# A change to a kernel

A Trainium2 kernel in raw Bass. Each change is traced through the code before it is run; then its result is given, and at the end why.

## The inputs

From the reference program:

~~~python
D_MODEL = 2048
BATCH = 1
SEQ = 256
DEPTH = 1
CHUNK = 64
D_MIX = D_MODEL
N_GROUPS = 4
GROUP_W = D_MIX // N_GROUPS
HEAD_DIM = 64
A_HEADS = GROUP_W // HEAD_DIM
A_HEAD_DIM = HEAD_DIM
A_LORA_W = 64
A_LORA_A = 64
A_LORA_G = 128
A_GN_EPS = A_HEAD_DIM * 1e-5
B_HEADS = GROUP_W // HEAD_DIM
B_HEAD_DIM = HEAD_DIM
IDX_HEADS = 4
IDX_DIM = 64
TOPK_MAX = 256
Q_BLOCK = 128
C_HEADS = GROUP_W // HEAD_DIM
C_HEAD_DIM = HEAD_DIM
LEFT_CHUNKS = 8
REL_CLIP = 256
D_HEADS = GROUP_W // HEAD_DIM
D_KEY_DIM = HEAD_DIM // 2
D_VAL_DIM = HEAD_DIM
RET_GN_EPS = 1e-5
D_FF = 256 * ((8 * D_MODEL // 3 + 255) // 256)
CONV_W = 3
LN_EPS = 1e-5
DEEPNORM_ALPHA = (2 * DEPTH) ** 0.25
DEEPNORM_BETA = (8 * DEPTH) ** -0.25
A_SPLITS = (GROUP_W, GROUP_W, GROUP_W, A_LORA_W, A_LORA_A, A_LORA_G)
B_SPLITS = (GROUP_W, B_HEAD_DIM, B_HEAD_DIM, IDX_HEADS * IDX_DIM, IDX_DIM, IDX_HEADS)
C_SPLITS = (GROUP_W, GROUP_W, GROUP_W)
A_COLS = sum(A_SPLITS)
B_COLS = sum(B_SPLITS)
def setup_inputs(seed: int = 0) -> dict:
    key = jax.random.key(seed)
    ks = iter(jax.random.split(key, 32))
    nrm = lambda shape, scale: jax.random.normal(next(ks), shape, F32) * scale
    L = DEPTH
    return {
        'x': nrm((BATCH, SEQ, D_MODEL), 1.0),
        'c': nrm((BATCH, D_MODEL), 1.0),
        'w_mod': nrm((L, D_MODEL, 6 * D_MODEL), 0.2 * D_MODEL ** -0.5),
        'b_mod': nrm((L, 6 * D_MODEL), 0.01),
        'w_in': nrm((L, D_MODEL, N_IN), D_MODEL ** -0.5),
        'rwkv_mu': jax.random.uniform(next(ks), (L, A_COLS), F32),
        'rwkv_w0': jax.random.uniform(next(ks), (L, GROUP_W), F32, -6.0, 1.0),
        'rwkv_w2': nrm((L, A_LORA_W, GROUP_W), 0.1 * A_LORA_W ** -0.5),
        'rwkv_a0': nrm((L, GROUP_W), 0.1),
        'rwkv_a2': nrm((L, A_LORA_A, GROUP_W), 0.1 * A_LORA_A ** -0.5),
        'rwkv_g2': nrm((L, A_LORA_G, GROUP_W), A_LORA_G ** -0.5),
        'rwkv_kk': 0.85 + nrm((L, GROUP_W), 0.05),
        'rwkv_ka': 1.0 + nrm((L, GROUP_W), 0.05),
        'rwkv_rk': nrm((L, A_HEADS, A_HEAD_DIM), 0.1),
        'rwkv_ln_g': 1.0 + nrm((L, GROUP_W), 0.02),
        'rwkv_ln_b': nrm((L, GROUP_W), 0.02),
        'chunk_rel_bias': nrm((L, C_HEADS, 2 * REL_CLIP + 1), 0.1),
        'w_out': nrm((L, D_MIX, D_MODEL), DEEPNORM_BETA * D_MIX ** -0.5),
        'ln1_g': 1.0 + nrm((L, D_MODEL), 0.02),
        'ln1_b': nrm((L, D_MODEL), 0.02),
        'w_up': nrm((L, D_MODEL, 2 * D_FF), D_MODEL ** -0.5),
        'conv_w': nrm((L, CONV_W, D_FF), CONV_W ** -0.5),
        'conv_b': nrm((L, D_FF), 0.02),
        'w_down': nrm((L, D_FF, D_MODEL), DEEPNORM_BETA * D_FF ** -0.5),
        'ln2_g': 1.0 + nrm((L, D_MODEL), 0.02),
        'ln2_b': nrm((L, D_MODEL), 0.02),
    }
def setup_inputs(seed=0):
    import zlib
    import numpy as np
    out = dict(_drawn_inputs(seed))
    spreads = {}
    factors = {'b_mod': 3.5,
     'rwkv_w2': 8.0,
     'rwkv_a0': 8.0,
     'rwkv_a2': 8.0,
     'rwkv_kk': 8.0,
     'rwkv_ka': 7.767,
     'rwkv_ln_g': 25.128,
     'rwkv_ln_b': 26.469,
     'chunk_rel_bias': 41.836,
     'ln1_g': 2.714,
     'ln1_b': 2.771,
     'conv_b': 8.0,
     'ln2_g': 22.997,
     'ln2_b': 22.07}
    for name, (base, spread) in spreads.items():
        noise = np.random.default_rng([zlib.crc32(name.encode()), seed]).standard_normal(out[name].shape)
        drawn = base * np.exp(spread * noise) if base else spread * noise
        out[name] = jnp.asarray(drawn.astype(out[name].dtype))
    for name, factor in factors.items():
        out[name] = (out[name] * factor).astype(out[name].dtype)
    return out
~~~

## The kernel

This version passes the check below. Parts that the changes do not touch are left out, as marked.

~~~python
import concourse.bass as bass
from concourse import mybir
from contextlib import ExitStack
D, T, P = 2048, 256, 128
KT = D // P
CHUNK, HD = 64, 64
GW = 512
HEADS = GW // HD
D_FF = 256 * ((8 * D // 3 + 255) // 256)
FT = D_FF // P
A_COLS, B_COLS, C_COLS, D_COLS = 3 * GW + 256, GW + 2 * HD + 4 * 64 + 64 + 4, 3 * GW, 2 * 256 + 2 * GW
B0, C0, D0 = A_COLS, A_COLS + B_COLS, A_COLS + B_COLS + C_COLS
# ... lines 13 to 18 left out
RING = 4
AHEAD = 3
N_IN_BLOCKS, N_OUT_BLOCKS, N_UP, N_DOWN_BLOCKS = 12, 4, D_FF // 512, 4
CH_IN = KT // 2
CH_DOWN = FT // 2
N0_OUT = N_IN_BLOCKS * CH_IN
N0_UP = N0_OUT + N_OUT_BLOCKS * CH_IN
N0_DOWN = N0_UP + 2 * N_UP * CH_IN
N_ALL = N0_DOWN + N_DOWN_BLOCKS * CH_DOWN
MOD_W = 1024
MOD_PARTS = 6 * D // MOD_W
MODS_IN = (MOD_PARTS - 2) * KT
UP_MODS = 4
SH1, SC1, GT1, SH2, SC2, GT2 = (16 * i for i in range(6))
# ... lines 33 to 47 left out
FIRST_CHUNKS = CH_IN
# ... lines 49 to 51 left out
def chunk_at(n):
    b, j = divmod(n, CH_IN)
    q = CH_IN // 2
    return (n // q % 2, n % q + n // CH_IN * q) if b < 2 else (b, j)
DONE_IN = [CH_IN + CH_IN // 2] + [CH_IN * (b + 1) for b in range(1, N_IN_BLOCKS)]
EARLY = [11, 15]
# ... lines 58 to 77 left out
def mods_at(n, half):
# ... lines 79 to 84 left out
    return (2 if n == AT_FROM + 1 else 1) if AT_FROM <= n < N_IN_BLOCKS * CH_IN - 2 else 0
def mod_turns():
    turns, part, q = {}, 4, 4 * KT + MODS_BESIDE_H
    for k in range(2 * N_IN_BLOCKS * CH_IN):
# ... lines 89 to 94 left out
    assert part == 8 and q == MODS_IN, (part, q)
# ... lines 96 to 98 left out
def encoder_layer(nc, x, c, w_mod, b_mod, w_in, rwkv_mu, rwkv_w0, rwkv_w2, rwkv_a0, rwkv_a2, rwkv_g2,
# ... lines 100 to 103 left out
    ds = bass.ds
    base = (nc.sbuf_base + 63) // 64 * 64
    def sb(name, shape, off_kb, dt=f32):
        return nc.alloc_sbuf_tensor_at(name, shape, dt, offset=base + int(off_kb * 1024))
    RAW = sb("RAW", [P, RING, 2, 512], 0)
    WHI = sb("WHI", [P, RING, 2, 512], 16, f32r)
    WLO = sb("WLO", [P, RING, 2, 512], 32, f32r)
    HHI = sb("HHI", [P, KT, T], 48, f32r)
    HLO = sb("HLO", [P, KT, T], 64, f32r)
    LN2G, LN2B = sb("LN2G", [P, D], 48), sb("LN2B", [P, D], 56)
    GB2, DGM2, ZT2 = sb("GB2", [P, D], 64), sb("DGM2", [P, 4, 512], 168), sb("ZT2", [P, 512], 76)
    FHI = sb("FHI", [P, FT, T], 80, f32r)
    FLO = sb("FLO", [P, FT, T], 80 + FT, f32r)
    MODR = sb("MODR", [P, RING, MOD_W], 80)
    ACC = sb("ACC", [P, 2, MOD_W], 96)
    PA = sb("PA", [P, 14, T], 104)
    DQK, DV, DG = sb("DQK", [P, 4, T], 104), sb("DV", [P, 2, GW], 108), sb("DG", [P, 2, GW], 112)
    BQ, BK = sb("BQ", [P, 4, T], 118), sb("BK", [P, 2, T], 122)
    BQI, BVW = sb("BQI", [P, 2, T], 124), sb("BVW", [P, 2, 68], 126)
    CQ, CK, CV = sb("CQ", [P, 4, T], 127), sb("CK", [P, 4, T], 131), sb("CV", [P, 2, GW], 135)
    W2A2, G2 = sb("W2A2", [P, GW], 139), sb("G2", [P, GW], 141)
    LNAG, LNAB = sb("LNAG", [P, GW], 147), sb("LNAB", [P, GW], 173)
    AL = sb("AL", [P, UNITS, T], 143)
    EM, SIG = sb("EM", [P, 2, P], 149), sb("SIG", [P, UNITS, T], 168.25)
    KKN, TA = sb("KKN", [P, T], 150), sb("TA", [P, T], 151)
    CU, EP = sb("CU", [P, 2, 129], 152), sb("EP", [P, 2, 129], 153.0625)
    LT, DI, DT = sb("LT", [P, 4, P], 154.25), sb("DI", [P, 4, P], 156.25), sb("DT", [P, 4, P], 158.25)
    XI, ET = sb("XI", [P, 4, P], 160.25), sb("ET", [P, 4, P], 162.25)
    GTR, FTR = sb("GTR", [P, 4, P], 154.25), sb("FTR", [P, 4, P], 156.25)
    VTA = sb("VTA", [P, 2, GW], 164.25)
    YSU, YSQ = sb("YSU", [P, 2, P], 175), sb("YSQ", [P, 2, GW], 168.25)
    MST = sb("MST", [P, HD], 172.5)
    TB, RK = sb("TB", [P, 2, 2, P], 180), sb("RK", [P, T], 182)
    RH, SA = sb("RH", [P, P], 183), sb("SA", [P, P], 183.5)
    AR, BH, KH = sb("AR", [P, 2, 2, P], 184), sb("BH", [P, T], 186), sb("KH", [P, T], 187)
    RN, SQ = sb("RN", [P, 4, T], 188), sb("SQ", [P, 4, T], 154.25)
    PB, PTB = sb("PB", [P, 2, 384], 147), sb("PTB", [P, 2, 384], 150)
    SC, RL, SEL = sb("SC", [P, 384], 153), sb("RL", [P, 2, T], 154.5), sb("SEL", [P, 384], 156.5, bf16)
    STD, BIA = sb("STD", [P, 2, 384], 157.25), sb("BIA", [P, HEADS, T], 160.25)
    X0, X1 = sb("X0", [P, 2, D], 176), sb("X1", [P, 2, D], 176)
    YG = [sb(f"Y{g}", [P, 2, GW], 176 + 4 * i) for i, g in enumerate("ABCD")]
    YA, YD = YG[0], YG[3]
    XT, HTMP = sb("XT", [P, KT, T], 120), sb("HTMP", [P, 4, T], 172)
    XR, GB1 = sb("XR", [P, 2, D], 104), sb("GB1", [P, D], 120)
    DGM1, ZT1 = sb("DGM1", [P, 4, 512], 128), sb("ZT1", [P, 512], 136)
    LN1G, LN1B = sb("LN1G", [P, D], 80), sb("LN1B", [P, D], 88)
    ACC2, MODR2 = sb("ACC2", [P, 2, MOD_W], 144), sb("MODR2", [P, RING, MOD_W], 152)
    CFT = sb("CFT", [P, CF_W], 192)
    PCOL, BMC, MC = sb("PCOL", [P, 256], 198), sb("BMC", [P, 96], 199), sb("MC", [P, 96], 199.5)
    SM = sb("SM", [P, 224], 199.875)
    CBT = sb("CBT", [P, CB_W], 200.75, bf16)
    PROW = sb("PROW", [P, 3, P], 172)
    GF, SF = sb("GF", [P, 4, T], 194), sb("SF", [P, 4, T], 201)
    def cf(name, n=128):
        return CFT[:, CF[name]:CF[name] + n]
    def cb(name, n=128, i=0):
        return CBT[:, CB[name] + i * 128:CB[name] + i * 128 + n]
    def pc(name, i=0):
        return PCOL[:, PR[name] + i:PR[name] + i + 1]
    def bc(ap, shape):
        return ap.unsqueeze(len(shape) - 1).broadcast_to(shape)
    IDENT, ONES, HEADS2, FLIP = cf("ident"), cf("ones"), cf("heads2"), cf("flip")
    IDB = cb("ident")
    OMU, CC = SM[:, 0:14], SM[:, 16:32]
    KMID, NKMID, IMID = SM[:, 32:34], SM[:, 34:36], SM[:, 36:38]
    BON = SM[:, 40:56]
    NM, SUM, REC = SM[:, 56:72], SM[:, 72:104], SM[:, 104:120]
    S1, S2, RS = SM[:, 120:136], SM[:, 136:152], SM[:, 152:168]
    W4, T8, CSG, EPS = SM[:, 168:176], SM[:, 176:184], SM[:, 184:200], SM[:, 200:203]
    CCOL, CC4 = SM[:, 204:220], SM[:, 184:188]
    BST, MV = SM[:, 56:104], SM[:, 104:112]
    SCG, SHB, CONV = SM[:, 120:136], SM[:, 136:152], SM[:, 152:168]
    with ExitStack() as ctx:
        def sem(name):
            return ctx.enter_context(nc.semaphore(name))
        G = [ctx.enter_context(nc.psum_tensor(f"G{i}", [P, 512], f32)) for i in range(4)]
        M = [ctx.enter_context(nc.psum_tensor(f"M{i}", [P, 512], f32)) for i in range(4)]
        raw_in = [sem(f"raw_in{i}") for i in range(RING)]
        mod_in = [sem(f"mod_in{i}") for i in range(RING)]
        hi_done, lo_done = sem("hi_done"), sem("lo_done")
        w_used = sem("w_used")
        evac = [sem("evac_even"), sem("evac_odd")]
        mod_done, mod_sum, mod_col = sem("mod_done"), sem("mod_sum"), sem("mod_col")
        c_in, cf_in, x_in, prow_in = sem("c_in"), sem("cf_in"), sem("x_in"), sem("prow_in")
        late_in, lnp_in, ln2_in, bias_in = sem("late_in"), sem("lnp_in"), sem("ln2_in"), sem("bias_in")
        pcol_pe, pcol_done, silu_c = sem("pcol_pe"), sem("pcol_done"), sem("silu_c")
        xt_pe, xt_act = sem("xt_pe"), sem("xt_act")
        h_new, h_hi, h_lo = sem("h_new"), sem("h_hi"), sem("h_lo")
        mixed, gates = sem("mixed"), sem("gates")
# ... lines 193 to 204 left out
        ln_var, ln_std, zn_done, zn_pe = sem("ln_var"), sem("ln_std"), sem("zn_done"), sem("zn_pe")
        x1_done = sem("x1_done")
        conv_cp, g_pre, g_sig = sem("conv_cp"), sem("g_pre"), sem("g_sig")
        f_hi, f_lo = sem("f_hi"), sem("f_lo")
# ... lines 209 to 215 left out
        EV2 = [EV1[0] + 4 * N_UP, EV1[1] + 2 * N_UP]
        def raw_count(n):
            double = sum(1 for m in range(n % RING, n + 1, RING) if m // CH_IN in (3, 5))
# ... lines 219 to 230 left out
        def _(sp):
# ... lines 232 to 249 left out
            cols = [[(0, GW)], [(GW, GW)], [(2 * GW, GW)], [(3 * GW, 256), (bqi, 256)], [(B0, GW)],
# ... lines 251 to 256 left out
            for n in range(N0_OUT):
                b, j = chunk_at(n)
                if n == CH_IN + RING:
# ... lines 260 to 264 left out
                if n == 2 * CH_IN:
                    sp.wait_ge(h_lo, KT)
# ... lines 267 to 270 left out
                for c0, w in cols[b]:
# ... lines 272 to 276 left out
            with sp.Fori(0, N_OUT_BLOCKS) as b:
                for j in range(CH_IN):
                    sp.wait_ge(lo_done, b * CH_IN + (N0_OUT + j - RING + 1))
                    sp.dma_start(RAW[:, j % RING, :, :], wo[:, 2 * j:2 * j + 2, ds(b * 512, 512)])\
                      .then_inc(raw_in[j % RING], 16)
            with sp.Fori(0, N_UP) as i:
                for j in range(2 * CH_IN):
                    half, jj = divmod(j, CH_IN)
                    sp.wait_ge(lo_done, i * (2 * CH_IN) + (N0_UP + j - RING + 1))
                    sp.dma_start(RAW[:, j % RING, :, :],
                                 wu[:, 2 * jj:2 * jj + 2, ds(i * 512 + half * D_FF, 512)])\
# ... lines 288 to 295 left out
                    sp.wait_ge(w_used, N0_DOWN)
                    sp.dma_start(LN2G[:, :], ln2_g[0, :].partition_broadcast(P)).then_inc(ln2_in, 16)
                    sp.dma_start(LN2B[:, :], ln2_b[0, :].partition_broadcast(P)).then_inc(ln2_in, 16)
            ov = out.rearrange("a (t p) d -> (a p) t d", p=P)
            for n in range(4):
                t, cols = 1 - n // 2, slice(n % 2 * (D // 2), (n % 2 + 1) * (D // 2))
                sp.wait_ge(out_ready[t], n % 2 + 1)
                sp.dma_start(ov[:, t, cols], X1[:, t, cols]).then_inc(out_sent, 16)
            sp.wait_ge(out_sent, 64)
        @block.gpsimd
        def _(pool):
            pool.memset(CU[:, :, 0:1], 0.0).then_inc(zeroed, 1)
            pool.memset(EPS[:, 0:1], LN_EPS).then_inc(zeroed, 1)
            wm = w_mod[0].rearrange("(p t) n -> p t n", t=KT)
            for q in range(4 * KT):
                m, t = divmod(q, KT)
                if q >= RING:
                    pool.wait_ge(mod_done, q - RING + 1)
                pool.dma_start(MODR[:, t % RING, :], wm[:, t, part_at(m) * MOD_W:(part_at(m) + 1) * MOD_W])\
                    .then_inc(mod_in[t % RING], 16)
            def parts(first, last):
                with pool.Fori(first, last) as m:
                    for t in range(KT):
                        pool.wait_ge(mod_done, m * KT + (t - RING + 1))
                        pool.dma_start(MODR[:, t % RING, :], wm[:, t, ds(m * MOD_W, MOD_W)])\
                            .then_inc(mod_in[t % RING], 16)
            parts(4, MOD_PARTS - 2)
            pool.wait_ge(d_done, 1)
            pool.wait_ge(mod_done, MODS_IN)
            pool.memset(ACC2[:, :, :], 0.0).then_inc(zeroed, 1)
            xv = x.rearrange("a (t p) d -> (a p) t d", p=P)
            for t in range(2):
                pool.dma_start(XR[:, t, :], xv[:, t, :]).then_inc(lnp_in, 16)
            pool.dma_start(LN1G[:, :], ln1_g[0, :].partition_broadcast(P)).then_inc(lnp_in, 16)
            pool.dma_start(LN1B[:, :], ln1_b[0, :].partition_broadcast(P)).then_inc(lnp_in, 16)
            def last_parts(i, ks):
                for k in ks:
                    pool.wait_ge(mod_done, i * 8 + (MODS_IN + k - RING + 1))
                    row, m = i * 4 + k // 2, MOD_PARTS - 2 + k % 2
                    pool.dma_start(MODR2[:, k % RING:k % RING + 1, :], wm[:, ds(row, 1), m * MOD_W:(m + 1) * MOD_W])\
# ... lines 336 to 342 stand in the diff
                        .then_inc(x1_done, 1)
            for n, c0 in enumerate(range(0, D, 512)):
                for t in range(2):
                    pool.wait_ge(x1_done, 2 * n + t + 1)
                    pool.tensor_tensor(X1[:, t, c0:c0 + 512], X1[:, t, c0:c0 + 512], LN1B[:, c0:c0 + 512], ALU.add)\
                        .then_inc(x1_done, 1)
            last_parts(0, range(RING, 8))
            with pool.Fori(1, UP_MODS) as i:
                last_parts(i, range(8))
            for n in range(2):
                cols = slice(n * (D // 2), (n + 1) * (D // 2))
                pool.wait_ge(scaled, n + 1)
                pool.tensor_tensor(X1[:, 1, cols], X1[:, 1, cols], LN2B[:, cols], ALU.add).then_inc(out_ready[1], 1)
        @block.scalar
        def _(act):
            def split_hi(n):
                if n >= N_ALL:
                    return
                s = n % RING
                act.wait_ge(raw_in[s], raw_count(n))
                if n >= RING:
                    act.wait_ge(w_used, n - RING + 1)
                if n // CH_IN == 5:
                    for dst, src in dup_views(WHI, s):
                        ins = act.activation(dst, src, ACT.Copy)
                    ins.then_inc(hi_done, 1)
                else:
                    act.activation(WHI[:, s, :, :], RAW[:, s, :, :], ACT.Copy).then_inc(hi_done, 1)
            def split_hi_at(s, groups, n):
                act.wait_ge(raw_in[s], groups * 16 + (RAW_SHIFT + 16))
                act.wait_ge(w_used, n + (1 - RING))
                act.activation(WHI[:, s, :, :], RAW[:, s, :, :], ACT.Copy).then_inc(hi_done, 1)
            act.wait_ge(c_in, 16)
            act.activation(CSG, CCOL, ACT.Sigmoid).then_inc(silu_c, 1)
            for g, (dst, n) in enumerate([(PCOL[:, 0:122], 122), (PCOL[:, 128:248], 120), (BMC[:, :], 96)]):
                act.wait_ge(pcol_pe, g + 1)
                act.activation(dst, M[g][:, 0:n], ACT.Copy).then_inc(pcol_done, 1)
            for r in range(8):
                act.wait_ge(xt_pe, r + 1)
                act.activation(XT[:, 2 * r:2 * r + 2, :], G[r % 4][:, :], ACT.Copy).then_inc(xt_act, 1)
# ... lines 383 to 511 left out
            def norm_d(part, late=False):
                if part == 0 or late:
                    head_norm(part, YD[:, :, :], YSQ[:, :, :], slice(0, 16), UNITS + 1)
            due = None, None
            for n in range(FIRST_CHUNKS, N0_OUT):
                for half in range(2):
                    u, f = due
                    if f in (0, 1):
                        head_norm(f, YA[:, :, u * P:(u + 1) * P], YSU[:, :, :], slice(4 * u, 4 * u + 4), u + 1)
# ... lines 521 to 538 left out
                if n == 10 * CH_IN - 1:
# ... lines 540 to 560 left out
            for t in range(2):
                act.wait_ge(ln_var, t + 1)
                act.activation(MV[:, 4 * t + 2:4 * t + 3], MV[:, 4 * t + 1:4 * t + 2], ACT.Sqrt,
                               bias=EPS[:, 0:1]).then_inc(ln_std, 1)
            for kt in range(KT):
                act.wait_ge(h_new, KT + kt + 1)
                act.activation(HHI[:, kt, :], HTMP[:, kt % 4, :], ACT.Copy).then_inc(h_hi, 1)
                if kt in EARLY:
                    split_hi(N0_UP + AHEAD + EARLY.index(kt))
            def up_block(i, early=0):
                for j in range(2 * CH_IN):
                    if j >= early:
                        split_hi_at((j + AHEAD) % RING, i * (2 * CH_IN // RING) + (N0_UP + j + AHEAD) // RING,
                                    i * (2 * CH_IN) + (N0_UP + j + AHEAD))
                    if j == CH_IN - 1:
                        act.wait_ge(w_used, i * (2 * CH_IN) + (N0_UP + CH_IN))
                        act.wait_ge(conv_cp, i + 1)
                        for k in range(4):
                            act.activation(GF[:, k, :], G[k // 2][:, (k % 2) * T:(k % 2) * T + T], ACT.Identity,
                                           scale=CONV[:, 4 + k:5 + k], bias=CONV[:, k:k + 1]).then_inc(g_pre, 1)
                        act.wait_ge(evac[0], i * 4 + (EV1[0] + 4))
                        act.activation(SF[:, :, :], GF[:, :, :], ACT.Sigmoid).then_inc(g_sig, 1)
                    if j == 2 * CH_IN - 1:
                        act.wait_ge(x1_done, 16)
                        act.wait_ge(evac[1], i * 2 + (EV1[1] + 2))
                        act.activation(FHI[:, ds(i * 4, 4), :], GF[:, :, :], ACT.Copy).then_inc(f_hi, 1)
            up_block(0, len(EARLY))
            with act.Fori(1, N_UP) as i:
                up_block(i)
# ... lines 590 to 596 left out
            for t in range(2):
                act.wait_ge(ln_var, 3 + t)
                act.activation(MV[:, 4 * t + 2:4 * t + 3], MV[:, 4 * t + 1:4 * t + 2], ACT.Sqrt,
                               bias=EPS[:, 0:1]).then_inc(ln_std, 1)
        @block.vector
        def _(dve):
            own = [0, None]
            def mark(ins):
                own[0] += 1
                return ins.then_inc(dve_own, 1)
            def settle():
                dve.wait_ge(dve_own, own[0] if own[1] is None else own[1] + own[0])
            def split_lo(n):
# ... lines 610 to 613 left out
                if n // CH_IN == 5:
# ... lines 615 to 624 left out
            def mod_add(m, t):
                q = m * KT + t
                dve.wait_ge(mod_in[t % RING], 16 * (q // RING + 1))
                a, w, ck = ACC[:, m % 2, :], MODR[:, t % RING, :], CC[:, t:t + 1]
# ... lines 629 to 632 left out
                else:
                    dve.wait_ge(mod_done, q)
                    ins = dve.scalar_tensor_tensor(a, w, ck, a, ALU.mult, ALU.add)
                ins.then_inc(mod_done, 1)
            def mod_cols(m):
                dve.wait_ge(mod_sum, m + 1)
                at = slice(8 * part_at(m), 8 * part_at(m) + 8)
# ... lines 640 to 643 left out
            mark(dve.tensor_tensor(CC, CCOL, CSG, ALU.mult))
            settle()
# ... lines 646 to 650 left out
            mark(dve.tensor_scalar(BMC[:, SC2:96], BMC[:, SC2:96], 1.0, None, ALU.add))
            settle()
# ... lines 653 to 658 left out
            def h_split(kt, done):
                dve.wait_ge(h_hi, done + kt + 1)
                dve.tensor_tensor(HLO[:, kt, :], HTMP[:, kt % 4, :], HHI[:, kt, :].bitcast(f32), ALU.subtract)\
                   .then_inc(h_lo, 1)
            dve.wait_ge(xt_act, 8)
            for half in range(2):
# ... lines 665 to 668 left out
                for kt in kts:
                    if kt >= 4:
                        dve.wait_ge(h_lo, kt - 3)
# ... lines 672 to 703 left out
            def setup(what):
# ... lines 705 to 709 left out
                elif what.startswith("inverse"):
                    settle()
                    r = RN[:, int(what[-1]), :]
                    mark(dve.reciprocal(r, r))
                elif what == "cumulate":
# ... lines 715 to 717 left out
                    settle()
# ... lines 719 to 721 left out
            def cumulate(u):
# ... lines 723 to 728 left out
                settle()
# ... lines 730 to 733 left out
            def hats(u):
                settle()
# ... lines 736 to 741 left out
            def rwkv(u, stage):
# ... lines 743 to 754 left out
                elif stage == "gram":
# ... lines 756 to 764 left out
                    settle()
# ... lines 766 to 772 left out
                    settle()
# ... lines 774 to 809 left out
            def head_norm(part, y, squares, s, count, eps):
# ... lines 811 to 814 left out
                if part == 0:
                    mark(dve.tensor_reduce(s1, yv, AX.X, ALU.add))
                    settle()
                    mark(dve.tensor_scalar(s1, s1, -1.0 / HD, None, ALU.mult))
                    settle()
                    dve.tensor_tensor(yv, yv, spread(s1), ALU.add).then_inc(centred, 1)
                elif part == 1:
                    dve.wait_ge(squared, count)
                    mark(dve.tensor_reduce(s2, sv, AX.X, ALU.add))
                    settle()
                    dve.tensor_scalar(s2, s2, 1.0 / HD, eps, ALU.mult, ALU.add).then_inc(var_sum, 1)
                elif part == 2:
                    dve.wait_ge(std_done, count)
                    mark(dve.reciprocal(rs, rs))
                    settle()
                    mark(dve.tensor_tensor(yv, yv, spread(rs), ALU.mult))
            def finish(u, f):
                cu = slice(u * P, (u + 1) * P)
# ... lines 833 to 836 left out
                if f < 3:
                    head_norm(f, y, YSU[:, :, :], slice(4 * u, 4 * u + 4), u + 1, A_EPS)
# ... lines 839 to 843 left out
                elif f == 2:
                    settle()
                    mark(dve.tensor_tensor(y, y, two(LNAG), ALU.mult))
                elif f == 3:
                    dve.wait_ge(lnab_in, 16)
                    settle()
                    mark(dve.tensor_tensor(y, y, two(LNAB), ALU.add))
                    settle()
                    mark(dve.tensor_tensor(y, y, v, ALU.add))
            def gate_a():
                settle()
# ... lines 855 to 858 left out
            def indexer(i):
                if i == 0:
# ... lines 861 to 863 left out
                    settle()
# ... lines 865 to 873 left out
            def best_keys(rnd):
# ... lines 875 to 879 left out
                settle()
                mark(dve.match_replace(sc, T8, sc, TAKEN))
                settle()
# ... lines 883 to 885 left out
            def attention(g, h):
# ... lines 887 to 893 left out
                if h in (5, 9):
# ... lines 895 to 900 left out
                    mark(dve.reciprocal(rec, sums))
                    settle()
# ... lines 903 to 915 left out
            def norm_d(part):
                if part == 0:
                    dve.wait_ge(ret_y, 2)
                head_norm(part, YD[:, :, :], YSQ[:, :, :], slice(0, 16), UNITS + 1, RET_EPS)
# ... lines 920 to 958 left out
                    if kind == "attention" and 13 <= a < 17:
                        dve.wait_ge(mod_col, 6)
                        gate_rows(GT1, DGM1, [a - 13])
                    if kind == "attention" and a < TOPK // 8:
                        best_keys(2 * a)
                        best_keys(2 * a + 1)
                if n == AT_FROM - 1:
                    gate_a()
                if n + 1 in DONE_IN[:-1]:
                    evac_in(DONE_IN.index(n + 1))
            def two_parts(col):
                dve.wait_ge(mod_sum, col // 8 + 2)
                dve.tensor_tensor(MC[:, col:col + 16], M[3][:, 0:16], BMC[:, col:col + 16], ALU.add)\
                   .then_inc(mod_col, 2)
            def y_tiles(rs):
                for r in rs:
                    dve.wait_ge(y_hi, r + 1)
                    dve.tensor_tensor(HLO[:, 2 * r:2 * r + 2, :].rearrange("p k n -> p (k n)"), M[r % 4][:, :],
                                      HHI[:, 2 * r:2 * r + 2, :].bitcast(f32).rearrange("p k n -> p (k n)"),
                                      ALU.subtract).then_inc(y_lo, 1)
            y_tiles(range(4))
            norm_d(2)
            evac_in(N_IN_BLOCKS - 1)
            settle()
            dve.wait_ge(evac[1], EV[11])
            dve.tensor_tensor(YD[:, :, :], YD[:, :, :], DG[:, :, :], ALU.mult).then_inc(d_done, 1)
            y_tiles((4, 5))
            for b in range(N_OUT_BLOCKS):
                for j in range(CH_IN):
                    split_lo(N0_OUT + b * CH_IN + j + AHEAD)
                    if b == 0 and j == 3:
                        y_tiles((6, 7))
                dve.wait_ge(w_used, N0_OUT + (b + 1) * CH_IN)
                dve.wait_ge(gb_act, 4)
                dve.wait_ge(lnp_in, 64)
                at = slice(b * 512, (b + 1) * 512)
                for t in range(2):
                    mark(dve.tensor_tensor(ZT1[:, :], G[2 * (b % 2) + t][:, :], GB1[:, at], ALU.mult))
                    settle()
# ... lines 998 to 1025 stand in the diff
                if kt >= 4:
                    dve.wait_ge(h_lo, KT + kt - 3)
                dve.tensor_scalar(HTMP[:, kt % 4, :], M[kt // 2 % 4][:, (kt % 2) * T:(kt % 2) * T + T],
                                  SCG[:, kt:kt + 1], SHB[:, kt:kt + 1], ALU.mult, ALU.add).then_inc(h_new, 1)
                if kt >= 2:
                    h_split(kt - 2, KT)
                if kt in EARLY:
                    split_lo(N0_UP + AHEAD + EARLY.index(kt))
            h_split(KT - 2, KT)
            h_split(KT - 1, KT)
            OWN_UP = 5
            n_own = own[0]
            def up_block(i, mods, early=0):
                own[0], own[1] = n_own, i * OWN_UP
                for j in range(2 * CH_IN):
                    if j >= early:
# ... lines 1042 to 1057 stand in the diff
                        ins.then_inc(conv_cp, 1)
                    if j == CH_IN - 1:
                        dve.wait_ge(conv_cp, i + 1)
                        for k in range(4):
                            g = G[k // 2][:, (k % 2) * T:(k % 2) * T + T]
                            dve.wait_ge(g_pre, i * 4 + (2 * (k // 2) + 2))
                            mark(dve.scalar_tensor_tensor(GF[:, k, 1:T], g[:, 0:T - 1], CONV[:, 8 + k:9 + k],
                                                          GF[:, k, 1:T], ALU.mult, ALU.add))
                        settle()
                        for k in range(4):
                            g = G[k // 2][:, (k % 2) * T:(k % 2) * T + T]
                            dve.scalar_tensor_tensor(GF[:, k, 2:T], g[:, 0:T - 2], CONV[:, 12 + k:13 + k],
                                                     GF[:, k, 2:T], ALU.mult, ALU.add).then_inc(evac[0], 1)
                    if j == 2 * CH_IN - 1:
                        dve.wait_ge(evac[0], i * 4 + (EV1[0] + 4))
                        dve.wait_ge(g_sig, i + 1)
                        gf, sf = GF[:, :, :].rearrange("p k n -> p (k n)"), SF[:, :, :].rearrange("p k n -> p (k n)")
                        mark(dve.tensor_tensor(gf, gf, sf, ALU.mult))
                        settle()
                        dve.wait_ge(w_used, i * (2 * CH_IN) + (N0_UP + 2 * CH_IN))
                        for k in range(2):
                            dve.tensor_tensor(gf[:, 512 * k:512 * k + 512], G[2 + k][:, :],
                                              gf[:, 512 * k:512 * k + 512], ALU.mult).then_inc(evac[1], 1)
                        dve.wait_ge(evac[1], i * 2 + (EV1[1] + 2))
                        dve.wait_ge(f_hi, i + 1)
                        dve.tensor_tensor(FLO[:, ds(i * 4, 4), :], GF[:, :, :], FHI[:, ds(i * 4, 4), :].bitcast(f32),
# ... lines 1084 to 1099 stand in the diff
            dve.wait_ge(x1_done, 16)
            for b in range(N_DOWN_BLOCKS):
                for j in range(CH_DOWN):
                    n = N0_DOWN + b * CH_DOWN + j
                    split_lo(n + AHEAD)
                at = slice(b * 512, (b + 1) * 512)
                dve.wait_ge(w_used, N0_DOWN + (b + 1) * CH_DOWN)
                for t in range(2):
                    mark(dve.tensor_tensor(ZT2[:, :], G[2 * (b % 2) + t][:, :], GB2[:, at], ALU.mult))
                    settle()
                    mark(dve.scalar_tensor_tensor(X1[:, t, at], X1[:, t, at], ALPHA, ZT2[:, :], ALU.mult, ALU.add))
                    settle()
                    mark(dve.bn_stats(BST[:, t * 24 + b * 6:t * 24 + b * 6 + 6], X1[:, t, at])) if b >= 2 else \
                        dve.bn_stats(BST[:, t * 24 + b * 6:t * 24 + b * 6 + 6], X1[:, t, at]).then_inc(evac[b % 2], 1)
            settle()
            dve.wait_ge(evac[1], EV2[1] + 2)
            dve.wait_ge(evac[0], EV2[0] + 2)
            for t in range(2):
                layer_stats(t)
            dve.wait_ge(ln2_in, 32)
            mean, rstd = (lambda t: MV[:, 4 * t:4 * t + 1]), (lambda t: MV[:, 4 * t + 3:4 * t + 4])
            dve.wait_ge(ln_var, 4)
            halves = [slice(0, D // 2), slice(D // 2, D)]
            for t in (1, 0):
                for n in range(2):
                    x1 = X1[:, t, halves[n]]
                    mark(dve.scalar_tensor_tensor(x1, x1, mean(t), LN2G[:, halves[n]], ALU.subtract, ALU.mult))
                    if t == 1 and n == 0:
                        for tt in range(2):
                            dve.wait_ge(ln_std, 3 + tt)
                            mark(dve.reciprocal(rstd(tt), MV[:, 4 * tt + 2:4 * tt + 3]))
                    settle()
                    if t == 1:
                        dve.tensor_scalar(x1, x1, rstd(t), None, ALU.mult).then_inc(scaled, 1)
                    else:
                        dve.scalar_tensor_tensor(x1, x1, rstd(t), LN2B[:, halves[n]], ALU.mult, ALU.add)\
                            .then_inc(out_ready[0], 1)
        @block.tensor
        def _(pe):
            def mm(out_, l, r, start=False, stop=False):
# ... lines 1140 to 1173 left out
            def first_parts(ms):
                for m in ms:
                    pe.wait_ge(mod_done, (m + 1) * KT)
# ... lines 1177 to 1179 left out
            def w_in_half(n, kk):
                b, j = chunk_at(n)
                s, banks = n % RING, pair(b)
                if kk == 0:
                    pe.wait_ge(lo_done, n + 1)
                    if b < 2:
                        pe.wait_ge(h_lo, 2 * j + 2)
# ... lines 1187 to 1205 left out
            rows = [slice(0, 64), slice(64, 128)]
# ... lines 1207 to 1223 left out
            def rwkv(u, stage):
# ... lines 1225 to 1230 left out
                cu = slice(u * P, (u + 1) * P)
# ... lines 1232 to 1281 left out
                elif stage == "state":
                    after_act("sa0")
                    for h in range(2):
                        hc = slice(h * 64, h * 64 + 64)
# ... lines 1286 to 1300 left out
                elif stage == "y1":
                    after_act("sa1")
                    for h in range(2):
                        hc = slice(h * 64, h * 64 + 64)
# ... lines 1305 to 1364 left out
            def retention(a):
# ... lines 1366 to 1371 left out
                for h in range(2 * a, min(2 * a + 2, HEADS + 1)):
                    if h < HEADS:
                        if h >= 2:
                            pe.wait_ge(ret_m, h - 1)
                        r, t = slice(32 * (h % 4), 32 * (h % 4) + 32), h // 4
# ... lines 1377 to 1380 left out
                    if h >= 1:
                        hh = h - 1
                        pe.wait_ge(ret_m, hh + 1)
                        hc, st = slice(hh * HD, (hh + 1) * HD), STD[:, hh % 2, :]
# ... lines 1385 to 1391 left out
            for n in range(N0_OUT):
                if n == FIRST_CHUNKS:
                    first_parts((2, 3))
                for half in range(2):
                    w_in_half(n, half)
                    if (n, half) in turns:
# ... lines 1398 to 1400 left out
                        pe.wait_ge(mod_done, (m + 1) * KT)
# ... lines 1402 to 1412 left out
                    elif kind == "attention":
                        attention(*divmod(a, HEADS + 2))
                    elif kind == "retention":
                        retention(a)
                    elif kind == "norm":
                        norm_d(a)
                if n == RW_TO:
                    gate_a()
            def gate_rows(dgm, done, banks):
                for nb in range(4):
                    pe.wait_ge(gb_dve, done + nb + 1)
                    mm(banks[nb][:, :], ONES, dgm[:, nb, :], start=True, stop=True).then_inc(gb_pe, 1)
            def y_tiles(rs):
                for r in rs:
                    if r >= 4:
                        pe.wait_ge(y_lo, r - 3)
                    for q in range(4):
                        kt, t = 2 * r + q // 2, q % 2
                        y = YG[kt // 4][:, t, (kt % 4) * P:(kt % 4 + 1) * P]
                        ins = pe.transpose(M[r % 4][:, q * P:(q + 1) * P], y, IDENT)
                    ins.then_inc(y_pe, 1)
            def w_out_chunks(b, js):
                for j in js:
                    if j == 0:
                        pe.wait_ge(evac[b % 2], EV0[b % 2] + 2 * (b // 2))
                    if b == 0:
                        pe.wait_ge(y_lo, j + 1)
                    pe.wait_ge(lo_done, N0_OUT + b * CH_IN + j + 1)
                    for kk in range(2):
                        kt = 2 * j + kk
                        ins = tm(j % RING, kk, kt, pair(b), kt == 0, kt == KT - 1)
                    ins.then_inc(w_used, 1)
            pe.wait_ge(ret_m, HEADS)
            pe.wait_ge(ret_y, 2)
            y_tiles(range(6))
            w_out_chunks(0, range(4))
            pe.wait_ge(d_done, 1)
            y_tiles((6, 7))
            w_out_chunks(0, (4, 5))
# ... lines 1452 to 1466 stand in the diff
                    kt, t = 2 * r + q // 2, q % 2
                    ins = pe.transpose(M[r % 4][:, q * P:(q + 1) * P], X1[:, t, kt * P:(kt + 1) * P], IDENT)
                ins.then_inc(zn_pe, 1)
            def up_block(i, first=False):
                for half in range(2):
                    pe.wait_ge(evac[half], i * (4, 2)[half] + EV1[half])
                    for j in range(CH_IN):
                        if first:
                            pe.wait_ge(h_lo, KT + 2 * j + 2 if half == 0 else 2 * KT)
                        pe.wait_ge(lo_done, i * (2 * CH_IN) + (N0_UP + half * CH_IN + j + 1))
                        for kk in range(2):
                            kt = 2 * j + kk
# ... lines 1479 to 1493 stand in the diff
                for bb in range(2):
                    pe.wait_ge(evac[bb], i * 2 + EV2[bb])
                    for j in range(CH_DOWN):
                        n = bb * CH_DOWN + j
                        pe.wait_ge(lo_done, i * (2 * CH_DOWN) + (N0_DOWN + n + 1))
                        if bb == 0 and 2 * j + 2 > FT - 4:
                            pe.wait_ge(f_lo, N_UP)
                        for kk in range(2):
                            kt = 2 * j + kk
                            ins = tm(n % RING, kk, kt, pair(bb), kt == 0, kt == FT - 1, FHI, FLO)
                        ins.then_inc(w_used, 1)
_INS = ['x', 'c', 'w_mod', 'b_mod', 'w_in', 'rwkv_mu', 'rwkv_w0', 'rwkv_w2', 'rwkv_a0', 'rwkv_a2', 'rwkv_g2',
        'rwkv_kk', 'rwkv_ka', 'rwkv_rk', 'rwkv_ln_g', 'rwkv_ln_b', 'chunk_rel_bias', 'w_out', 'ln1_g', 'ln1_b',
        'w_up', 'conv_w', 'conv_b', 'w_down', 'ln2_g', 'ln2_b']
def _constants():
    import numpy as np
    p = np.arange(P)
    eye = np.eye(P)
    f = np.zeros((P, CF_W))
    f[:, 0:128] = eye
    f[:, 128:256] = 1.0
    f[:, 256:384] = (p[:, None] // HD) == (p[None, :] // HD)
    f[:, 384:512] = eye[:, ::-1]
    t = np.arange(T)
    for j in range(2):
        gamma = 1.0 - 2.0 ** (-5.0 - (4 * j + p // 32))
        f[:, 512 + j * T:512 + (j + 1) * T] = gamma[:, None] ** (t[None, :] - 128.0)
        f[:, 1024 + j * T:1024 + (j + 1) * T] = gamma[:, None] ** (128.0 - t[None, :]) * 32 ** -0.5
    b = np.zeros((P, CB_W))
    b[:, 0:128] = eye
    r, q = p[:, None], p[None, :]
    for l in range(LEVELS + 1):
        w = 2 ** l
        m = (r // (2 * w) == q // (2 * w)) & (r // w % 2 == 1) & (q // w % 2 == 0)
        b[:, CB["level"] + l * 128:CB["level"] + (l + 1) * 128] = m
        if l == 0:
            b[:, CB["level0t"]:CB["level0t"] + 128] = m.T
    b[:, CB["su"]:CB["su"] + 128] = r < q
    b[:, CB["iu"]:CB["iu"] + 128] = r <= q
# ... lines 1533 to 1540 left out
def kernel(**inputs):
# ... lines 1542 to 1552 left out
    args.append(nc.dram_tensor("out_0_dram", (1, T, D), _mybir.dt.float32, kind="ExternalOutput").ap())
# ... lines 1554 to 1556 left out
~~~

## The check

Each version is built for the chip and then run in the instruction-level simulator with its race detector on. The run must end, and the outputs must be finite and agree with the reference within bounds. A version can fail by a data race, a semaphore race, a deadlock, NaN or inf, wrong values, a read of memory that it has not written, or a refusal by the build. The simulator fills memory that was never written with NaN and refuses most reads of bytes that still belong to an earlier tile. The race detector takes semaphore waits and drains, with what follows from them, as order. Queue order serves between TensorE's matmuls and transposes, except in the row-tile case below; on another engine it does not order a compute instruction's write after an earlier compute instruction's read, whatever the distance. It also counts as data races, when nothing orders them, two engines on one PSUM bank and 32-partition quadrant, reads included; two matmuls from different row tiles of one tiling mode into one bank and quadrant; and two Pool instructions in which different Q7 cores both read or both write the same 16 partitions, the cores being counted from each operand's start partition. A wait on an engine's compute instruction covers its earlier compute instructions. Most reads of SBUF or PSUM bytes last written under another tensor's name are refused, padding included.

## Change 1, to the kernel above

~~~diff
--- before.py
+++ after.py
@@ -336,7 +336,8 @@
                         .then_inc(mod_in[k % RING], 16)
             last_parts(0, range(RING))
             pool.wait_ge(zn_pe, 8)
-            pool.wait_ge(zn_done, 2)
+            pool.wait_ge(zn_done, 4)
+            pool.wait_ge(h_lo, 2 * KT)
             for c0 in range(0, D, 512):
                 for t in range(2):
                     pool.tensor_tensor(X1[:, t, c0:c0 + 512], X1[:, t, c0:c0 + 512], LN1G[:, c0:c0 + 512], ALU.mult)\
@@ -998,28 +999,28 @@
                     mark(dve.scalar_tensor_tensor(X1[:, t, at], XR[:, t, at], ALPHA, ZT1[:, :], ALU.mult, ALU.add))
                     settle()
                     dve.bn_stats(BST[:, t * 24 + b * 6:t * 24 + b * 6 + 6], X1[:, t, at]).then_inc(evac[b % 2], 1)
-                if b == 0:
-                    two_parts(SC2)
             def layer_stats(t):
                 dve.bn_aggr(MV[:, 4 * t:4 * t + 2], BST[:, 24 * t:24 * t + 24]).then_inc(ln_var, 1)
-            def normalise(t):
-                dve.wait_ge(ln_std, t + 1)
-                mark(dve.reciprocal(MV[:, 4 * t + 3:4 * t + 4], MV[:, 4 * t + 2:4 * t + 3]))
-                settle()
-                return dve.tensor_scalar(X1[:, t, :], X1[:, t, :], MV[:, 4 * t:4 * t + 1],
+            def normalise(t, cols):
+                return dve.tensor_scalar(X1[:, t, cols], X1[:, t, cols], MV[:, 4 * t:4 * t + 1],
                                          MV[:, 4 * t + 3:4 * t + 4], ALU.subtract, ALU.mult)
             dve.wait_ge(evac[0], EV1[0])
             dve.wait_ge(evac[1], EV1[1])
             for t in range(2):
                 layer_stats(t)
+            two_parts(SC2)
             dve.wait_ge(mod_col, MOD_PARTS - 2)
             mark(dve.tensor_tensor(SCG, PCOL[:, PR["ln1_g"]:PR["ln1_g"] + KT], MC[:, SC2:SC2 + KT], ALU.mult))
             mark(dve.tensor_tensor(SHB, PCOL[:, PR["ln1_b"]:PR["ln1_b"] + KT], MC[:, SC2:SC2 + KT], ALU.mult))
             settle()
             mark(dve.tensor_tensor(SHB, SHB, MC[:, SH2:SH2 + KT], ALU.add))
             for t in range(2):
-                normalise(t).then_inc(zn_done, 1)
+                dve.wait_ge(ln_std, t + 1)
+                mark(dve.reciprocal(MV[:, 4 * t + 3:4 * t + 4], MV[:, 4 * t + 2:4 * t + 3]))
             settle()
+            for half in range(2):
+                for t in range(2):
+                    normalise(t, slice(half * D // 2, (half + 1) * D // 2)).then_inc(zn_done, 1)
             for kt in range(KT):
                 if kt % 2 == 0:
                     dve.wait_ge(zn_pe, kt // 2 + 1)
@@ -1042,16 +1043,16 @@
                         split_lo_at((j + AHEAD) % RING, i * (2 * CH_IN) + (N0_UP + j + AHEAD))
                     if mods and j % 2:
                         k = j // 2
-                        dve.wait_ge(mod_in[k % RING], i * 32 + (16 * MODS_IN // RING + 16 * (k // RING + 1)))
+                        dve.wait_ge(mod_in[k % RING], i * 32 + (16 * MODS_IN // RING + 16 * (k // RING + 1) - 32))
                         dve.wait_ge(conv_cp, i + 1)
-                        dve.wait_ge(mod_done, i * 8 + (MODS_IN + k - 1))
+                        dve.wait_ge(mod_done, i * 8 + (MODS_IN + k - 9))
                         a = ACC2[:, k % 2, :]
                         dve.scalar_tensor_tensor(a, MODR2[:, k % RING, :], CC4[:, k // 2:k // 2 + 1], a,
                                                  ALU.mult, ALU.add).then_inc(mod_done, 1)
                     if j == 0:
                         if mods:
-                            dve.wait_ge(mod_done, i * 8 + MODS_IN)
-                            dve.tensor_copy(CC4, CC[:, ds(i * 4, 4)])
+                            dve.wait_ge(mod_done, i * 8 + (MODS_IN - 8))
+                            dve.tensor_copy(CC4, CC[:, ds(i * 4 - 4, 4)])
                         dve.wait_ge(evac[0], i * 4 + EV1[0])
                         for k, name in enumerate(("conv_b", "conv2", "conv1", "conv0")):
                             ins = dve.tensor_copy(CONV[:, 4 * k:4 * k + 4], PCOL[:, ds(i * 4 + PR[name], 4)])
@@ -1084,16 +1085,16 @@
                                           ALU.subtract).then_inc(f_lo, 1)
                 assert own[0] - n_own == OWN_UP, own[0] - n_own
             dve.wait_ge(zeroed, 3)
-            up_block(0, True, len(EARLY))
-            with dve.Fori(1, UP_MODS) as i:
+            up_block(0, False, len(EARLY))
+            with dve.Fori(1, UP_MODS + 1) as i:
                 up_block(i, True)
-            own[0], own[1] = n_own + OWN_UP * UP_MODS, None
-            up_block(UP_MODS, False)
             own[0], own[1] = n_own + OWN_UP * (UP_MODS + 1), None
+            up_block(UP_MODS + 1, False)
+            own[0], own[1] = n_own + OWN_UP * (UP_MODS + 2), None
             two_parts(GT2)
             dve.wait_ge(mod_col, MOD_PARTS)
             gate_rows(GT2, DGM2)
-            with dve.Fori(UP_MODS + 1, N_UP) as i:
+            with dve.Fori(UP_MODS + 2, N_UP) as i:
                 up_block(i, False)
             own[0], own[1] = n_own + OWN_UP * N_UP, None
             dve.wait_ge(gb_act, 8)
@@ -1452,15 +1453,15 @@
             pe.wait_ge(y_lo, 8)
             gate_rows(DGM1, 0, M)
             w_out_chunks(0, (6, 7))
+            for b in range(1, N_OUT_BLOCKS):
+                w_out_chunks(b, range(CH_IN))
             pe.wait_ge(mod_done, MODS_IN)
             pe.wait_ge(gb_act, 4)
             for m in (8, 9):
                 mod_reduce(m, at=8 * (m % 2))
-            for b in range(1, N_OUT_BLOCKS):
-                w_out_chunks(b, range(CH_IN))
             pe.wait_ge(mod_col, 10)
-            pe.wait_ge(zn_done, 2)
             for r in range(8):
+                pe.wait_ge(zn_done, 2 + 2 * (r // 4))
                 if r >= 4:
                     pe.wait_ge(h_new, KT + 2 * (r - 3))
                 for q in range(4):
@@ -1479,15 +1480,15 @@
                             ins = fm(j % RING, kk, kt, pair(half), kt == 0, kt == KT - 1)
                         ins.then_inc(w_used, 1)
             up_block(0, True)
-            with pe.Fori(1, UP_MODS + 1) as i:
+            with pe.Fori(1, UP_MODS + 2) as i:
                 up_block(i)
             pe.wait_ge(mod_done, MOD_PARTS * KT)
             for m in (MOD_PARTS - 2, MOD_PARTS - 1):
                 mod_reduce(m, ACC2, 8 * (m % 2))
-            up_block(UP_MODS + 1)
+            up_block(UP_MODS + 2)
             pe.wait_ge(mod_col, MOD_PARTS)
             gate_rows(DGM2, 4, M)
-            with pe.Fori(UP_MODS + 2, N_UP) as i:
+            with pe.Fori(UP_MODS + 3, N_UP) as i:
                 up_block(i)
             pe.wait_ge(f_lo, N_UP - 1)
             with pe.Fori(0, N_DOWN_BLOCKS // 2) as i:
~~~

### Trace

1. Hunks in order.
 - Pool: the wait on `zn_done` goes from 2 to 4 and a wait on `h_lo` for 2*KT is added, before the LN1G multiply of X1.
 - DVE after w_out: `two_parts(SC2)` moves behind `layer_stats`. The reciprocals are taken first, and X1 is normalised in column halves with four `zn_done` increments.
 - DVE `up_block`: the constants for `mod_in`, `mod_done` and the CC slice move back by one block (MODR2, ACC2, CC4).
 - DVE driver: mods run in i=1..4 rather than 0..3, block 5 is separate, then `two_parts(GT2)`, then blocks from 6.
 - PE: `mod_reduce` of parts 8 and 9 moves behind all w_out chunks, and the transposes wait for `zn_done` 2 or 4.
 - PE driver: blocks 0..5, `mod_reduce` from ACC2, block 6, `gate_rows`, blocks 7 on.

2. Pool waits. Can they deadlock? `last_parts(0, range(RING))` with k=3 needs `mod_done` MODS_IN, already reached. `h_lo` 32 comes from DVE `h_split(KT - 1, KT)`, which follows `h_hi` from ACT and `zn_pe` from PE; none of these printed steps needs `x1_done`. The first consumer of `x1_done` is ACT, `act.wait_ge(x1_done, 16)` at j=15 of block 0, later than `h_lo` 32. The X1 rewrite follows `zn_pe` 8, so the transposes have read X1. This closes.

3. Halved normalise. Transpose r reads kt=2r and 2r+1. For r=0..3 that is kt 0..7, columns 0..1023. DVE writes (half 0, t 0) and (half 0, t 1), so `zn_done` 2 covers both. For r=4..7 the wait is 2+2*1=4, which covers half 1. The slice `half * D // 2` gives 0, 1024, 2048. The reciprocals, SCG and SHB are marked and `settle()` stands before the loop. The mean in MV is covered because `ln_std` t+1 follows ACT's wait on `ln_var`. Nothing is left open here.

4. Part 8/9 reduction. DVE now waits for `mod_sum` in `two_parts(SC2)` after all four w_out blocks are evacuated; PE raises it after those blocks' chunks. PE needs no later value for it beyond `mod_done` MODS_IN and `gb_act` 4. The result is in M[3], read by `two_parts`, and PE overwrites M[3] with transpose r=3 only after `pe.wait_ge(mod_col, 10)`. ACC lies at 96..104 KB; the new loads XR at 104..120, LN1G at 80..88 and LN1B at 88..96 do not touch it. FHI reaches 96 KB only in block 4. This closes. The body of `mod_reduce` is left out.

5. Mod counts in the shifted blocks. For i=1, k=0: `mod_in` wait is 32 + 4*MODS_IN + 16 - 32 = 4*MODS_IN + 16, the first MODR2 load of slot 0. `mod_done` wait is 8 + MODS_IN - 9 = MODS_IN - 1. For k=2 it is MODS_IN + 1, which orders the second add into ACC2[:, 0]. For i=2, k=5: `mod_in` 64 + 4*MODS_IN + 32 - 32 = 4*MODS_IN + 64, the fourth load of slot 1. For i=4, k=7: `mod_done` wait MODS_IN + 30, and the last increment makes MODS_IN + 32 = 192 = MOD_PARTS*KT. CC4 takes CC columns 0..3 for i=1 and 12..15 for i=4, matching the row `i * 4 + k // 2` in the loads, i=0..3. The CC4 copy precedes the CONV copy that raises `conv_cp`, and the adds wait `conv_cp` i+1. Pool's waits run i=0..3 against the same `mod_done`. The counts agree.

6. Own counts. Blocks 0..4 use 25 marks, then block 5 starts with `own[1]` = 25 and ends at 30 = OWN_UP*(UP_MODS + 2). The Fori then starts at i=6 with 30. They agree.

7. Deadlock between the drivers? PE runs blocks 0..5, reduces, then block 6. DVE runs blocks 0..5, then waits in `two_parts(GT2)`. PE reaches the reduction after block 5, whose chunks DVE splits inside its own block 5 or earlier. After `mod_sum` DVE goes on and PE's block 6 is fed. No cycle.

8. Lifetimes of ACC2 and MODR2, since their use is now a block later. D_FF = 256*((5461 + 255)//256) = 256*22 = 5632, so FT = 44 and N_UP = 11. `FLO = sb("FLO", [P, FT, T], 80 + FT, f32r)` starts at 124 KB and holds 1 KB per kt, ending at 168 KB. `ACC2` is at 144, 8 KB, thus 144..152; `MODR2` is 152..168. Both lie inside FLO. Block i writes FLO[:, 4i..4i+3], that is 124+4i to 128+4i KB:
 - block 4: 140..144, just below ACC2;
 - block 5: 144..148, exactly ACC2[:, 0, :];
 - block 6: 148..152, ACC2[:, 1, :];
 - block 7 on: MODR2.
The last MODR2 read is in block 4, so MODR2 is safe. ACC2 is the question: is the reduction ordered before block 5's FLO write?

9. Before the change, DVE ran up to block 4, then `two_parts(GT2)` waited `mod_sum`, and only then block 5 wrote FLO at 144 KB. That wait was the order. Now `up_block(UP_MODS + 1, False)`, block 5, stands ahead of `two_parts(GT2)`. Its end reads:
 `dve.wait_ge(w_used, i * (2 * CH_IN) + (N0_UP + 2 * CH_IN))`, for i=5 N0_UP + 96;
 the `evac[1]` wait on its own multiplies;
 `dve.wait_ge(f_hi, i + 1)`, ACT's FHI copy of block 5;
 then the FLO subtraction into 144..148 KB.
On PE the last chunk of block 5 raises `w_used` to N0_UP + 96, and only afterwards come `pe.wait_ge(mod_done, MOD_PARTS * KT)` and `mod_reduce(m, ACC2, 8 * (m % 2))` for m = 10 and 11.

10. Can another wait order them? `w_used` N0_UP + 96 belongs to a matmul issued before the reduction. ACT's `f_hi` follows `evac[1]`, a DVE increment, and `x1_done`; neither follows `mod_sum`. The splits ahead use `lo_done` and ring slots of chunks up to block 6's first three, freed by block 5's chunks. PE waits on no `f_lo` before the reduction. So PE's ACC2 read and DVE's FLO write are both released after block 5's last chunk, with no path either way. The Trainium skill's architecture page says engines run in parallel and synchronise only through semaphores, so nothing else orders them. The left-out body of `mod_reduce` cannot repair this, because DVE waits on none of its increments before the write.

11. Timing decides only what happens to the value: DVE still has two 512-wide multiplies, an ACT copy of 1024 elements and the subtraction to go, so PE probably reads ACC2 first and the numbers may be right. The pair stays unordered on every schedule. If DVE came first, PE would read FLO's bytes under the ACC2 name, a less likely form.

12. Weighing. Steps 2 to 7 close. The fault is the block 5 FLO write over ACC2[:, 0, :] against PE's `mod_reduce` for part 10, lacking the `mod_sum` wait that used to precede it. It should be reported as a data race in SBUF.

Verdict before the run: it fails with a data race (chance of passing: 3 in 100).

### Result

The version failed with a data race.

~~~text
RaceCondition: Single-core race (core 0)
WRITE(FLO_60) without proper synchronization with prior op READ(ACC2_126) which is PE instruction #5572, but this WRITE is only synchronized with PE instructions through #5565.
Prior Instruction I-9430 :  PE Matmult out=[dt.float32@M3_set+6:[[512, 128], [1, 1]]] in=[dt.float32@CFT_128_set+128:[[1536, 128], [1, 1]], dt.float32@ACC2_126_set+768:[[2048, 128], [1, 128]]] start_tensor_calc=True stop_tensor_calc=True tile_size=(128, 128) tile_position=(0, 0) 
Current Instruction I-4463 : DVE TensorTensor wait:S[f_hi]>=6 out=[dt.float32r@FLO_60_set+5120:[[11264, 128], [1, 1024]]] in=[dt.float32@GF_135_set:[[1024, 128], [1, 1024]], dt.float32@FHI_59_set+5120:[[11264, 128], [1, 1024]]] op=AluOpType.subtract  update:S[f_lo]++1
~~~

## Trying a fix

Step 9 found this fault: `ACC2_126_set+768` is PE's part 10 read, #5572; `FLO_60_set+5120` is DVE's block 5 write, ordered only through PE #5565. A repair must put `mod_sum` 12 before that write; moving `two_parts(GT2)` ahead of block 5 alone would deadlock.

~~~diff
--- before.py
+++ after.py
@@ -1037,5 +1037,5 @@
             OWN_UP = 5
             n_own = own[0]
-            def up_block(i, mods, early=0):
+            def up_block(i, mods, early=0, summed=False):
                 own[0], own[1] = n_own, i * OWN_UP
                 for j in range(2 * CH_IN):
@@ -1082,4 +1082,6 @@
                         dve.wait_ge(evac[1], i * 2 + (EV1[1] + 2))
                         dve.wait_ge(f_hi, i + 1)
+                        if summed:
+                            dve.wait_ge(mod_sum, MOD_PARTS)
                         dve.tensor_tensor(FLO[:, ds(i * 4, 4), :], GF[:, :, :], FHI[:, ds(i * 4, 4), :].bitcast(f32),
                                           ALU.subtract).then_inc(f_lo, 1)
@@ -1090,5 +1092,5 @@
                 up_block(i, True)
             own[0], own[1] = n_own + OWN_UP * (UP_MODS + 1), None
-            up_block(UP_MODS + 1, False)
+            up_block(UP_MODS + 1, False, summed=True)
             own[0], own[1] = n_own + OWN_UP * (UP_MODS + 2), None
             two_parts(GT2)
~~~

`mod_sum` 12 follows the reductions of parts 10 and 11, so both halves of ACC2 are read before FLO blocks 5 and 6 overwrite them. PE reaches those reductions after block 5's chunks, all split before the new wait, so no cycle is seen. No mark is added and `OWN_UP` holds. The remaining risk is the left-out body of `mod_reduce`, or a later fault in the delayed `gate_rows` that the race hid. Chance of passing: 88 in 100.

The patched version passed the check.

The run bears out the cause and shows no second fault; no chip ran it. The patch cures the race. It asks a little more than needed: `ACC2[:, 0, :]` needs only part 10's reduction, yet count 12 includes part 11's. So the "must" of the try is too strict: `mod_sum` 11 before the write would do, since part 10 is reduced first. The forecast's order from `mod_sum` rests on the left-out `mod_reduce`. Block 6 needs no mending; `two_parts(GT2)` precedes it. No run tested the hunks singly.

## Why change 1 failed

The deciding rule, from the check and the Trainium skill's architecture page, is that engines are ordered only through semaphores. Before the change, `two_parts(GT2)` stood ahead of block 5, and its `mod_sum` wait protected these lines. A chip could be harmed: were DVE first, part 10 would sum `FLO` bytes. That order is not run.

The trace in hindsight. The forecast before the first run was right. Steps 8 to 10 decided it: the 144 KB arithmetic, the lost `mod_sum` wait, and the absence of another path. Step 2 is false where it calls ACT the first consumer of `x1_done`: Pool waits on its own increments first, in `pool.wait_ge(x1_done, 2 * n + t + 1)`. ACT is the first on another engine, so the step's conclusion stands. Step 4 rests partly on the left-out body of `mod_reduce`, for which instruction raises `mod_sum`; the patched version, which keeps the moved reduction and waits on `mod_sum` once more, supports it. Step 11's "PE probably reads ACC2 first" is a guess about timing that the result does not settle for a chip. The patched version also keeps the halved normalise and the shifted counts, so the doubts of steps 2, 3, 5, 6 and 7 close with it for the simulator.

To carry over. When work is moved a loop block later across engines, compare the addresses of its scratch tensors with what each block writes, and check that the wait which used to precede the overlapping write still does, or that another path orders the pair.
